# A change to a kernel

A Trainium2 kernel in raw Bass. Each change is traced through the code before it is run; then its result is given, and at the end why.

## The inputs

From the reference program:

~~~python
D_MODEL = 1024
BATCH = 1
SEQ = 256
DEPTH = 1
D_RNN = D_MODEL
RNN_BLOCKS = 16
RNN_BLOCK_W = D_RNN // RNN_BLOCKS
CONV_W = 4
LRU_C = 8.0
HEAD_DIM = 64
N_Q_HEADS = D_MODEL // HEAD_DIM
N_KV_HEADS = 4
GQA_GROUP = N_Q_HEADS // N_KV_HEADS
WINDOW = 128
ATTN_BLOCK = WINDOW
ROPE_THETA = 10000.0
Q_W = N_Q_HEADS * HEAD_DIM
KV_W = N_KV_HEADS * HEAD_DIM
D_FF = 4 * D_MODEL
PLE_DIM = 256
NORM_EPS = 1e-6
IN_WIDTHS = [D_RNN, D_RNN, Q_W, KV_W, KV_W, D_MODEL, D_MODEL]
IN_TOTAL = int(sum(IN_WIDTHS))
SPLIT_IDX = [int(v) for v in np.cumsum(IN_WIDTHS)[:-1]]
CHUNK = 64
Q_BLOCK = 128
MLA_HEADS = 8
Q_LORA = 384
KV_LORA = 256
NOPE_DIM = 64
ROPE_DIM = 32
V_DIM = 64
POOL_WIDTH = 512
POOL_WINDOWS = (2, 4, 8, 16)
N_POOL_GROUPS = len(POOL_WINDOWS)
POOL_GROUP_DIM = POOL_WIDTH // N_POOL_GROUPS
MEM_LEN = 256
MEM_HEADS = 4
MEM_HEAD_DIM = D_MODEL // MEM_HEADS
N_GROUPS = 4
EXPERTS_PER_GROUP = 8
N_EXPERTS = N_GROUPS * EXPERTS_PER_GROUP
EXPERT_FF = 256
TOP_K = 2
def setup_inputs(seed=0):
    out = dict(first_inputs(seed))
    for name, value in second_inputs(seed + 1).items():
        if name != "x":
            out[name + "_2"] = value
    return out
def setup_inputs(seed=0):
    import zlib
    import numpy as np
    out = dict(_drawn_inputs(seed))
    spreads = {}
    factors = {'g_mix': 4.034,
     'conv_b': 2.882,
     'b_rg': 8.0,
     'b_ig': 8.0,
     'q_gain': 5.504,
     'k_gain': 8.0,
     'sinks': 4.079,
     'g_ple': 8.0,
     'mix_norm_g_2': 6.359,
     'q_norm_g_2': 8.0,
     'kv_norm_g_2': 8.0,
     'xattn_norm_g_2': 8.0,
     'mem_norm_g_2': 8.0,
     'ffn_norm_g_2': 2.837,
     'b_router_group_2': 34.766,
     'b_router_expert_2': 12.628,
     'final_norm_g_2': 7.957}
    for name, (base, spread) in spreads.items():
        noise = np.random.default_rng([zlib.crc32(name.encode()), seed]).standard_normal(out[name].shape)
        drawn = base * np.exp(spread * noise) if base else spread * noise
        out[name] = __import__('jax').numpy.asarray(drawn.astype(out[name].dtype))
    for name, factor in factors.items():
        out[name] = (out[name] * factor).astype(out[name].dtype)
    return out
~~~

## The kernel

This version passes the check below. Parts that the changes do not touch are left out, as marked.

~~~python
from contextlib import ExitStack
import numpy as np
import concourse.bass as bass
from concourse import mybir
ALU = mybir.AluOpType
ACT = mybir.ActivationFunctionType
AXX = mybir.AxisListType.X
F = mybir.dt.float32
R = mybir.dt.float32r
I32 = mybir.dt.int32
S = 256
D = 1024
# ... lines 13 to 15 left out
EPS = 1e-6
# ... lines 17 to 32 left out
def constants():
    at, n = offsets(CONSTS)
    c = np.zeros((128, n), np.float32)
    c[:, at["ident"]:at["ident"] + 128] = np.eye(128, dtype=np.float32)
    q = np.arange(128)[:, None]
    k = np.arange(128)[None, :]
    m = at["mask1"]
    c[:, m:m + 128] = np.where(k <= q, 0.0, NEG)
    c[:, m + 128:m + 256] = np.where(k > q, 0.0, NEG)
    c[:, m + 256:m + 384] = np.where(k <= q, 0.0, NEG)
    m = at["mask2"]
    c[:, m:m + 128] = np.where(k // 64 <= q // 64, 0.0, NEG)
    c[:, m + 256:m + 384] = np.where(k // 64 <= q // 64, 0.0, NEG)
    inv = (np.float32(10000.0) ** (-np.arange(0, 64, 2, dtype=np.float32) / np.float32(64))).astype(np.float32)
    ang = (np.arange(S, dtype=np.float32)[:, None] * inv[None, :]).astype(np.float32)
    m = at["rope"]
    for t in range(2):
        c[:, m + 32 * t:m + 32 * t + 32] = np.cos(ang[128 * t:128 * t + 128])
        c[:, m + 64 + 32 * t:m + 96 + 32 * t] = np.sin(ang[128 * t:128 * t + 128])
    c[:, at["inv"]:at["inv"] + 16] = (
        np.float32(1.0) / (np.float32(10000.0) ** (np.arange(0, 32, 2, dtype=np.float32) / np.float32(32))))
    c[:, at["order"]:at["order"] + 4] = 4 - np.arange(4)
    c[:, at["order"] + 4:at["order"] + 36] = 32 - np.arange(32)
    for g, w in enumerate((2, 4, 8, 16)):
        c[:, at["count"] + 16 * g:at["count"] + 16 * g + 16] = 1.0 / np.minimum(np.arange(16) + 1, w)
    c[:, at["slots"]:at["slots"] + 64] = np.arange(64) + 1
    c[:, at["upper"]:at["upper"] + 128] = q < k
    c[:, at["ones"]:at["ones"] + 128] = 1.0
    for j in range(2):
        c[64 * j:64 * j + 36, at["fold"]:at["fold"] + 36] = np.eye(36, dtype=np.float32)
# ... lines 63 to 66 left out
def plan_units():
    u = []
    def mat(name, lead, k, cols, key=None):
        nk = k // 128
        for b, (c0, w) in enumerate(cols):
# ... lines 72 to 99 left out
    u += [(("w_xo_2", b, r), [("w_xo_2", (0,), 512 * r, 4, 512 * b, 512, 0)]) for r in range(2) for b in range(2)]
    u.append((("router", 0, 0), [("w_router_group_2", (0,), 0, 8, 0, 4, 0), ("w_router_expert_2", (0,), 0, 8, 0, 32, 4)]))
    for kind, p in EXPERT_ORDER:
        if kind == "in":
            for r in range(4):
                u.append((("moe_in", p, r), [(("w_exp_gate_2", "w_exp_up_2")[r // 2], 2 * p, r % 2, 2, 0, 1024, 0)]))
        else:
            for k in range(2):
                u.append((("moe_out", p, k), [("w_exp_down_2", 2 * p, k, 2, 0, 1024, 0)]))
    return u
GROUPS = ([("x", 0), ("x", 1), ("qkv", 0), ("qkv", 1), ("qkv", 2), ("g", 0), ("g", 1)] + [("gates", b) for b in range(4)] +
          [("w_rnn_proj", 0), ("w_rnn_proj", 1)] + [("w_xkv_2", b) for b in range(4)] +
          [("w_attn_proj", 0), ("w_attn_proj", 1), ("w_out", 0), ("w_out", 1)] + [("w_up", b) for b in range(8)] +
          [("p", 0), ("w_ple_proj", 0), ("w_ple_proj", 1), ("w_ple_gate", 0), ("w_ple_gate", 1)] + [("lat", b) for b in range(3)] +
          [("w_q_up_2", 0), ("w_q_up_2", 1), ("w_kv_up_2", 0), ("w_kv_up_2", 1)] + [("gates2", b) for b in range(4)] +
          [ ("w_pool_branch_2", 0), ("w_pool_branch_2", 1), ("w_attn_branch_2", 0), ("w_attn_branch_2", 1),
           ("w_mix_out_2", 0), ("w_mix_out_2", 1), ("w_xq_2", 0), ("w_xq_2", 1), ("w_xo_2", 0), ("w_xo_2", 1), ("router", 0)])
TURNS = [("x", 8), ("mem", 8), ("m", 8), ("mlp", 8), ("p", 2), ("ple", 8), ("mix2", 8), ("q", 3), ("k", 2), ("m2", 8), ("xa", 8),
         ("ffn", 8)]
SQUARES = [("x", 2), ("mem", 2), ("w_out", 4), ("mlp", 4), ("ple", 4), ("q", 2), ("k", 2), ("w_mix_out_2", 4), ("w_xo_2", 4)]
SCALES = ["x", "mlp", "ple", "mix2", "qk", "xa", "ffn"]
SEMAPHORES = (
    [f"raw_{i}" for i in (*range(NRAW), "rd", "ga", "gb", "bt", "th", "tl", "ra", "rc", "rb", "s0", "s1")] +
    ["d_x", "d_rows", "d_first", "d_const", "d_bd", "d_bcast", "d_mem", "d_pos", "d_gffn", "d_poolw", "d_p", "d_fing",
# ... lines 124 to 130 stand in the diff
     "t2_mm", "t2", "xs_mm", "xmax", "xexp", "xprob", "xt_mm", "xt", "xv_mm", "xo_hi", "xo_lo", "xs_scaled", "logits",
     "route_e", "mask_d", "xo_first", "rank_mm", "root", "sums", "flag", "rank", "weights", "xn_hi", "xn_lo",
     "sel", "cs_w", "ch_mm", "ch", "g_mm", "g_x", "rise_t", "rise_g", "ht_mm", "ht", "half_mm", "yy_hi", "yy_lo", "spread",
     "xt_sum", "h_weighted", "out_x", "out_a", "out_y"])
SEQ = S
def starts(rows):
    return offsets(rows)[0]
def build(nc, A, out):
    with ExitStack() as ctx:
        S = {k: ctx.enter_context(nc.semaphore(f"s_{k}")) for k in SEMAPHORES}
        PE, ACTE, DVE, POOL, SP = nc.tensor, nc.scalar, nc.vector, nc.gpsimd, nc.sync
        def sb(name, n, dt=F):
            return ctx.enter_context(nc.sbuf_tensor(name, [128, n], dt))
        RAW = [sb(f"raw{i}", SLOT) for i in range(NRAW)]
        X = sb("X", 2048)
        S0 = sb("S0", 2048)
        S1 = sb("S1", 2048)
        KW = sb("KW", 512)
        PC = sb("PC", 137)
        ROW = sb("ROW", 256)
        CAT, CN = offsets(CONSTS)
        CT = sb("CT", CN)
        NR = sb("NR", 128)
        SM = sb("SM", 768)
# ... lines 155 to 184 left out
        def small(n):
            o = small_at[0]
            small_at[0] += n
            assert small_at[0] <= 768, small_at
            return SM[:, o:o + n]
        units = plan_units()
        U = {key: i for i, (key, _) in enumerate(units)}
# ... lines 192 to 204 left out
        for i, (_, parts) in enumerate(units):
# ... lines 206 to 208 left out
        def shape_of(i):
            _, parts = units[i]
            return parts[0][3], sum(p[5] for p in parts)
        GN = {key: n for n, key in enumerate(GROUPS)}
        def banks_of(key):
            return (6, 7) if GN[key] % 2 else (4, 5)
        def evicted(key, n=2):
            before = [k for k in GROUPS[GN[key] % 2:GN[key]:2] if k[0] != "p"]
            return S[f"evict{GN[key] % 2}"], 2 * len(before) + n
        def freed(key):
            return evicted(key, 0)
        TB_, SQ = starts(TURNS), starts(SQUARES)
        def scaled(name):
            return S["rs"], SCALES.index(name) + 1
        gq = small(64)
        gk = small(64)
        snk = small(16)
        rb = small(36)
        ssq = {"x": small(2)}
        rsx, hrsx = small(2), small(2)
        eps, seed, unused = small(1), small(2), small(1)
        hb, sp4, sp4n, sp8n = small(16), small(8), small(8), small(8)
        nsnk, least, gffn = small(16), small(1), small(8)
# ... lines 232 to 238 stand in the diff
            ssq[name] = small(4)
        pos_i = small(2).bitcast(I32)
        posf, ang, kk_, cs = small(2), small(32), small(32), small(64)
        ssq["q"], ssq["k"] = small(2), small(2)
        mx4, dn4 = small(8), small(8)
        L = small(72)
        rs_of = {name: small(2) for name in ("mlp", "ple", "mix2", "xa", "ffn")}
        rs_of["qk"] = small(4)
        rs_of["q"], rs_of["k"] = rs_of["qk"][:, 0:2], rs_of["qk"][:, 2:4]
        s2_of = {name: small(2) for name in ("mlp", "ple", "mix2", "xa", "ffn")}
        mlp_rs2, ple_hrs, mix_hrs, xa_rs, xa_nrs = small(2), small(2), small(2), small(2), small(2)
        RSB = ROW[:, :]
        XR = v3(RA, 8, 260)
        QK = v3(RC, 2, 1024)
        KV = v3(RD, 2, 512)
        Xv = v3(X, 2, 1024)
        XC = [TMP[:, 0:256], TMP[:, 256:512]]
        T2 = TMP[:, 768:1024]
        GT_ = [TMP[:, 0:512], TMP[:, 512:1024]]
        MV = v3(RB, 2, 1024)
        TB = KW[:, 0:512].rearrange("p (f t n) -> p f t n", f=8, t=2)
        KD = v3(GA, 2, 512)
        EB = v3(RC, 2, 1024)
# ... lines 262 to 273 left out
        SC2 = 1.0 / float(np.sqrt(96.0))
# ... lines 275 to 311 left out
        def load(i):
# ... lines 313 to 329 left out
            elif m >= 0 and slot(i) == "s0":
                SP.wait_ge(S["square"], SQ["w_xo_2"] + 4)
# ... lines 332 to 366 left out
        def sp_main():
            SP.dma_start(v3(X, 2, D), A["x"][0].rearrange("(t p) d -> p t d", p=128)).then_inc(S["d_x"], 16)
# ... lines 369 to 379 left out
            for j, name in enumerate(("w_rg", "w_ig")):
# ... lines 381 to 386 left out
            for dst, src in ((gq, A["q_gain"][0]), (gk, A["k_gain"][0]), (snk, A["sinks"][0]),
# ... lines 388 to 487 left out
        def pe_row(rs, b):
            for t in range(2):
                m = PE.matmul(PB[b][:, 128 * t:128 * t + 128], rs[:, t:t + 1].to_broadcast([128, 128]), ident, start=True, stop=True,
# ... lines 491 to 635 left out
        def pe_main():
# ... lines 637 to 643 left out
            for c in range(8):
                if c >= 4:
                    PE.wait_ge(*copied(c - 4))
                for t in range(2):
                    m = PE.transpose(PB[c % 4][:, 128 * t:128 * t + 128], v3(X, 2, D)[:, t, c:1024:8], ident)
# ... lines 649 to 680 left out
            def turn_mem(*chunks):
                if chunks[0] == 0:
                    PE.wait_ge(S["mem_scaled"], 2)
                pe_turn("mem", v3(RB, 2, D), chunks, banks=(2, 3), free=lambda b: [(S["kq_T"], 6)])
# ... lines 685 to 687 left out
            def values_0():
                PE.wait_ge(S["turn_lo"], TB_["mem"] + 8)
                pe_turn_probs(0, 0, 8)
            at_proj = {(0, 0): {4 + j: (lambda j=j: pe_turn_q(j)) for j in range(4)},
                       (0, 1): {1: scores_0, 5: lambda: pe_scores(0, 1)},
                       (1, 0): {e: (lambda c=c: turn_mem(c)) for c, e in enumerate((1, 2, 4, 5))},
                       (1, 1): {e: (lambda c=c: turn_mem(4 + c)) for c, e in enumerate((1, 2, 4, 5))}}
# ... lines 695 to 702 left out
            for b in range(2):
                for r in range(2):
                    pe_tokens(("w_rnn_proj", b), r, 2, 1, 0, 512, (lambda kk: (S["y_lo"], kk // 2 + 1)) if b == 0 else None,
                              at_proj[b, r])
            for b in range(4):
                for r in range(2):
                    if b < 2:
                        pe_features(("w_xkv_2", b), r, 2, 0, turned("mem") if b == 0 else None, at_xkv[b, r])
# ... lines 711 to 715 left out
            def turn_x(name, before, chunks, free=None, **how):
                pe_turn(name, v3(X, 2, D), chunks, ready=lambda c: evicted((before, c // 4)), free=free, **how)
# ... lines 718 to 740 left out
            def turn_ple(chunks):
                pe_turn("ple", v3(X, 2, D), chunks, banks=(0, 2, 1, 3), ready=lambda c: (S["mlp_x"], 2 if c < 4 else 4),
# ... lines 743 to 746 left out
            def turn_mix2(chunks):
                pe_turn("mix2", v3(X, 2, D), chunks, ready=lambda c: (S["ple_x"], 2 if c < 4 else 4),
# ... lines 749 to 831 left out
            for t in range(2):
                PE.wait_ge(*evicted(("w_xo_2", 1), t + 1))
                for c in range(4, 8):
                    if t == 0:
                        PE.wait_ge(*ffn_turned(c - 4))
                    m = PE.transpose(PB[c % 4][:, 128 * t:128 * t + 128], v3(X, 2, D)[:, t, 128 * c:128 * c + 128], ident)
# ... lines 838 to 853 left out
            both_tiles = MK[:, 0:32].unsqueeze(1).to_broadcast([128, 2, 32])
# ... lines 855 to 870 left out
        def act_turn(name, chunks, gain, which, scale=1.0, c0=0, banks=(0, 1, 2, 3), free=None):
# ... lines 872 to 879 left out
        def act_square(name, n, junk, src):
            if SQ[name] + n:
                ACTE.wait_ge(S["square"], SQ[name] + n)
            ACTE.activation(junk, src, ACT.Square, accum_out=ssq[name][:, n:n + 1]).then_inc(S["square"], 1)
        def act_resid_squares(name, b, tiles=(0, 1)):
            for t in tiles:
                ACTE.wait_ge(*evicted((name, b), t + 1))
                j = 2 * t + b
                if SQ[name] + 2 * b + t:
                    ACTE.wait_ge(S["square"], SQ[name] + 2 * b + t)
                ACTE.activation(S0[:, 512 * j:512 * j + 512], half(X, t, b), ACT.Square,
                                accum_out=ssq[name][:, j:j + 1]).then_inc(S["square"], 1)
# ... lines 892 to 904 left out
        def act_rnn_gates(c):
# ... lines 906 to 916 left out
            if c == 0:
                ACTE.wait_ge(S["square"], 4)
# ... lines 919 to 926 left out
        def act_gelu_square(j):
# ... lines 928 to 933 left out
            else:
                ACTE.wait_ge(S["gelu"], j - 1)
            ACTE.activation(GT_[j % 2], chunk(RB, 2 * j, 2), ACT.Square, scale=float(np.sqrt(0.044715))).then_inc(S["gelu_sq"], 1)
        def act_gelu_tanh(j):
            ACTE.wait_ge(S["gelu_q"], j + 1)
            ACTE.activation(GT_[j % 2], GT_[j % 2], ACT.Tanh, scale=0.7978845608028654).then_inc(S["gelu_t"], 1)
        def act_rnn_out(j):
            ACTE.wait_ge(S["rnn_y"], j + 1)
            ACTE.activation(chunk(TH[1], 2 * j, 2), chunk(RB, 2 * j, 2), ACT.Copy).then_inc(S["y_hi"], 1)
        def act_turn_k():
            for j in range(2):
                ACTE.wait_ge(S["kq_mm"], j + 1)
                if j == 0:
                    ACTE.wait_ge(S["qk_sum"], 3)
                ACTE.activation(KT[:, 512 * j:512 * j + 512], PB[2 + j][:, :], ACT.Copy).then_inc(S["kq_T"], 1)
        def act_turn_q():
            ACTE.wait_ge(S["scan"], 8)
            for j in range(4):
                ACTE.wait_ge(S["kq_mm"], j + 3)
                ACTE.activation(S1[:, 512 * j:512 * j + 512], PB[2 + j % 2][:, :], ACT.Copy).then_inc(S["kq_T"], 1)
        def act_exps(n, *two):
            SS, w = SSV[n].rearrange("p (h n) -> p h n", h=4), W[n % 2]
            ACTE.wait_ge(S["negmax"], n + 1)
            for i in [i for x in two for i in (2 * x, 2 * x + 1)]:
                h = heads_of(n)[i]
# ... lines 959 to 965 stand in the diff
            ACTE.activation(W[n % 2]["sk"], W[n % 2]["sk"], ACT.Exp).then_inc(S["sk_exp"], 1)
        def act_probs(n, two):
            for i in (2 * two, 2 * two + 1):
                ACTE.wait_ge(S["pt_mm"], 4 * n + i + 1)
                if n not in (0, 4) or i >= 2:
                    ACTE.wait_ge(S["val_mm"], 4 * n + i - 1)
                ACTE.activation(AREA[n][i % 2], PB[(2, 0)[i % 2]][:, 0:384], ACT.Copy).then_inc(S["pt"], 1)
        def act_values(n, two, free=None):
            c = DST[n] + heads_of(n)[2 * two] // 2
            ACTE.wait_ge(S["val_mm"], 4 * n + 2 * two + 2)
            if free is not None:
                ACTE.wait_ge(*free)
            ACTE.activation(chunk(TH[1], c), PB[3][:, 0:256], ACT.Copy, scale=1.0).then_inc(S["o_hi"], 1)
        def act_m_exps(h):
            E, mm, dd = S0[:, 512 * (h % 2):512 * (h % 2) + 512], mx4[:, 2 * h:2 * h + 2], dn4[:, 2 * h:2 * h + 2]
            ACTE.wait_ge(S["xmax"], h + 1)
            if h >= 2:
                ACTE.wait_ge(S["xt_mm"], h - 1)
            for t in range(2):
                ACTE.activation(E[:, 256 * t:256 * t + 256], PB[h % 2][:, 256 * t:256 * t + 256], ACT.Exp, bias=mm[:, t:t + 1],
                                scale=xa_rs[:, t:t + 1], accum_out=dd[:, t:t + 1]).then_inc(S["xexp"], 1)
        def act_m_turn(h):
            ACTE.wait_ge(S["xt_mm"], h + 1)
            if h >= 2:
# ... lines 990 to 996 left out
        def act_main():
# ... lines 998 to 1017 left out
            act_square("x", 0, S0[:, D:2 * D], v3(X, 2, D)[:, 0, :])
# ... lines 1019 to 1022 left out
            act_square("x", 1, S0[:, D:2 * D], v3(X, 2, D)[:, 1, :])
            for b in range(2):
                for r in range(2):
                    act_unit("x", b, r)
                    if (b, r) == (0, 0):
                        ACTE.wait_ge(S["used"], 1)
                        ACTE.wait_ge(S["turn_lo"], TB_["x"] + 8)
                        ACTE.dma_start(v3(S1, 2, D), A["mem_2"][0].rearrange("(t p) d -> p t d", p=128)).then_inc(S["d_mem"], 16)
# ... lines 1031 to 1039 left out
            for c in range(8):
# ... lines 1041 to 1045 left out
                if c == 0:
                    ACTE.wait_ge(S["d_mem"], 16)
                    for t in range(2):
                        act_square("mem", t, S0[:, 0:D], v3(S1, 2, D)[:, t, :])
                if c in (2, 4, 6):
# ... lines 1051 to 1056 left out
                    if b < 2:
                        ACTE.activation(v3(GA, 2, 512, 1024 * b), QK[:, :, 512 * b:512 * b + 512], ACT.Square).then_inc(S["qk_sq"], 1)
                    else:
                        ACTE.activation(v3(KT, 2, 256), KV[:, :, 0:256], ACT.Square).then_inc(S["qk_sq"], 1)
# ... lines 1061 to 1096 left out
            ACTE.wait_ge(S["y_lo"], 4)
            ACTE.dma_start(v3(RB, 2, D), A["mem_2"][0].rearrange("(t p) d -> p t d", p=128)).then_inc(S["d_mem"], 16)
# ... lines 1099 to 1101 left out
            ACTE.wait_ge(S["mem_rs"], 1)
            for t in range(2):
                ACTE.activation(v3(RB, 2, D)[:, t, :], v3(RB, 2, D)[:, t, :], ACT.Copy, scale=mrs[:, t:t + 1]).then_inc(S["mem_scaled"], 1)
            act_turn("mem", range(4), "mem_norm_g_2", 0, banks=(2, 3), free=[(S["used"], U["gates", 3, 1] + 1)])
            act_unit("w_rnn_proj", 1, 0)
            act_turn("mem", range(4, 8), "mem_norm_g_2", 0, banks=(2, 3))
# ... lines 1108 to 1189 left out
            for n in range(4):
# ... lines 1191 to 1193 left out
                ACTE.wait_ge(S["square"], SQ["mlp"] + n)
                ACTE.activation(S0[:, 512 * j:512 * j + 512], half(X, t, h), ACT.Square,
                                accum_out=ssq["mlp"][:, j:j + 1]).then_inc(S["square"], 1)
# ... lines 1197 to 1207 left out
            for b in range(2):
                for t in range(2):
                    n = 2 * b + t
                    ACTE.wait_ge(S["ple_x"], n + 1)
                    ACTE.wait_ge(S["square"], SQ["ple"] + n)
                    j = 2 * t + b
                    ACTE.activation(S0[:, 512 * j:512 * j + 512], half(X, t, b), ACT.Square,
                                    accum_out=ssq["ple"][:, j:j + 1]).then_inc(S["square"], 1)
# ... lines 1216 to 1329 left out
                    ACTE.wait_ge(S["turn_mm"], TB_["ffn"] + c + 1)
                    ACTE.activation(chunk(S1, c), PB[c % 4][:, 0:256], ACT.Copy, scale=col("ffn_norm_g_2", c)).then_inc(S["turn_hi"], 1)
            ACTE.activation(unused, eps, ACT.Sqrt).then_inc(S["root"], 1)
            act_ffn(range(4))
            act_resid_squares("w_xo_2", 0)
            act_unit("w_xo_2", 1, 1)
            act_resid_squares("w_xo_2", 1)
            act_ffn((5, 7))
            ACTE.wait_ge(S["sums"], 1)
            act_seed(s2_of["ffn"], D)
            act_done(("router", 0), 0)
            ACTE.activation(ROW[0:100, 0:256], PB[banks_of(("router", 0))[0]][0:100, 0:256], ACT.Copy).then_inc(S["logits"], 1)
            ACTE.activation(unused, eps, ACT.Exp).then_inc(S["root"], 1)
            for i in range(2):
                ACTE.activation(UO[:, 128 * i:128 * i + 128], cst("upper", 128, 128 * i), ACT.Copy).then_inc(S["const_r"], 1)
            ACTE.wait_ge(*scaled("ffn"))
            for t in range(2):
                ACTE.activation(XN4[0][:, t], by_chunks[:, t], ACT.Copy, scale=rs_of["ffn"][:, t:t + 1]).then_inc(S["xn_hi"], 1)
            ACTE.wait_ge(S["route_e"], 1)
            ACTE.activation(eg, eg, ACT.Exp).then_inc(S["step_a"], 1)
            ACTE.wait_ge(S["route_e"], 2)
            ACTE.activation(e2, e2, ACT.Exp).then_inc(S["step_a"], 1)
        def pool_main():
            POOL.memset(ROW[:, :], 0.0).then_inc(S["zero"], 1)
            POOL.memset(RB[:, :], 0.0).then_inc(S["blocks_0"], 1)
# ... lines 1355 to 1360 stand in the diff
            POOL.memset(SEL0[:, :].bitcast(F).rearrange("p (a n) -> p a n", n=64)[:, :, CAP:64], 0.0).then_inc(S["zero"], 1)
        steps = [0]
        def dve_then(ins):
            steps[0] += 1
            ins.then_inc(S["step_d"], 1)
        def dve_after():
            DVE.wait_ge(S["step_d"], steps[0])
        def dve_lo(i):
            if i >= ROUTER:
                return
            DVE.wait_ge(S["hi"], i)
            DVE.tensor_tensor(lo_of(i), raw_of(i), hi_of(i).bitcast(F), ALU.subtract).then_inc(S["lo"], 1)
        def dve_unit(*key):
            dve_lo(U[key] + NW - 1)
        def dve_rsqrt(dst, sums, last=None):
            w = dst.shape[-1]
            v, y, t, m = NR[:, 0:w], NR[:, 40:40 + w], NR[:, 80:80 + w], NR[:, 20:22]
            at = 0
            for ss, n in sums:
                dve_then(DVE.tensor_scalar(v[:, at:at + ss.shape[-1]], ss, 1.0 / n, EPS, ALU.mult, ALU.add))
                at += ss.shape[-1]
            dve_after()
            if w == 2:
                dve_then(DVE.tensor_scalar(m, v, -0.5, None, ALU.mult))
            dve_then(DVE.tensor_scalar(t.bitcast(I32), v.bitcast(I32), 1, None, ALU.logical_shift_right))
            dve_after()
            dve_then(DVE.tensor_scalar(y.bitcast(I32), t.bitcast(I32), -1.0, float(0x5f3759df), ALU.mult, ALU.add))
            for i in range(3):
                o = dst if i == 2 else y
                dve_after()
                if w == 2:
                    for c in range(2):
                        a, g = slice(c, c + 1), y[:, c:c + 1]
                        dve_then(DVE.tensor_scalar(t[:, a], m[:, a], g, g, ALU.mult, ALU.mult))
                else:
                    dve_then(DVE.tensor_tensor(t, y, y, ALU.mult))
                    dve_after()
                    dve_then(DVE.scalar_tensor_tensor(t, t, -0.5, v, ALU.mult, ALU.mult))
                dve_after()
                ins = DVE.scalar_tensor_tensor(o, t, 1.5, y, ALU.add, ALU.mult)
                if i == 2 and last is not None:
                    ins.then_inc(S[last], 1)
                else:
                    dve_then(ins)
        def act_seed(ss, n):
            ACTE.activation(seed, ss, ACT.Sqrt, bias=eps, scale=1.0 / n).then_inc(S["root"], 1)
        def dve_rsqrt_seeded(dst, ss, n, nth):
            v, y, t, m = NR[:, 0:2], NR[:, 40:42], NR[:, 80:82], NR[:, 20:22]
            dve_then(DVE.tensor_scalar(v, ss, 1.0 / n, EPS, ALU.mult, ALU.add))
# ... lines 1410 to 1419 left out
        def dve_scale(name, ss, n, rs, also=None):
            DVE.wait_ge(S["square"], SQ[SQ_OF[name]] + dict(SQUARES)[SQ_OF[name]])
# ... lines 1422 to 1426 left out
            if also is None:
                dve_rsqrt(rs, [(ss, n)], last="rs")
                return
            dve_rsqrt(rs, [(ss, n)])
            dve_after()
            also().then_inc(S["rs"], 1)
        def dve_turn(name, chunks, gain, which, scale=1.0, c0=0, banks=(0, 1, 2, 3)):
# ... lines 1434 to 1437 left out
        def dve_conv(c):
            x, xc = XR[:, c, :], XC[c % 2]
            DVE.wait_ge(S["xc0"], c + 1)
            for j in range(1, 4):
                if j > 1:
                    dve_after()
                ins = DVE.scalar_tensor_tensor(xc, x[:, j:j + 256], col("conv_w", 8 * j + c), xc, ALU.mult, ALU.add)
                if j == 3:
                    ins.then_inc(S["xc"], 1)
                else:
                    dve_then(ins)
# ... lines 1449 to 1456 left out
        def dve_gelu_in(j):
            DVE.wait_ge(S["gelu_sq"], j + 1)
            DVE.scalar_tensor_tensor(GT_[j % 2], GT_[j % 2], 1.0, chunk(RB, 2 * j, 2), ALU.add, ALU.mult).then_inc(S["gelu_q"], 1)
        def dve_gelu_out(j):
            g = chunk(RB, 2 * j, 2)
            DVE.wait_ge(S["gelu_t"], j + 1)
            DVE.scalar_tensor_tensor(g, GT_[j % 2], 1.0, g, ALU.add, ALU.mult).then_inc(S["gelu"], 1)
        def dve_scan(j):
            u = XR[:, 2 * j:2 * j + 2, 0:256]
            if j == 0:
                DVE.wait_ge(S["rnn_root"], 1)
                DVE.wait_ge(S["rnn_u"], 8)
            dve_then(DVE.scalar_tensor_tensor(u, u, 0.5, pair(S0, j), ALU.mult, ALU.mult))
            dve_after()
            for c in (2 * j, 2 * j + 1):
                DVE.tensor_tensor_scan(XR[:, c, 0:256], chunk(S1, c), XR[:, c, 0:256], 0.0, ALU.mult, ALU.add).then_inc(S["scan"], 1)
        def dve_rnn_out(j):
            DVE.wait_ge(S["gelu"], j + 1)
            DVE.wait_ge(S["scan"], 2 * j + 2)
            g = pair(RB, j)
            DVE.scalar_tensor_tensor(g, g, 0.5, XR[:, 2 * j:2 * j + 2, 0:256], ALU.mult, ALU.mult).then_inc(S["rnn_y"], 1)
        def dve_rnn_lo(j):
            DVE.wait_ge(S["y_hi"], j + 1)
            DVE.tensor_tensor(chunk(TL[1], 2 * j, 2), chunk(RB, 2 * j, 2), chunk(TH[1], 2 * j, 2).bitcast(F),
                              ALU.subtract).then_inc(S["y_lo"], 1)
        h5 = "p t (h n) -> p t h n"
        def rope_args(n):
            if n < 2:
                return QK[:, :, 512 * n:512 * n + 512].rearrange(h5, h=8), 8, 0
            return KV[:, :, 0:256].rearrange(h5, h=4), 4, 4
        def dve_rope(n, *steps):
            src, nh, f0 = rope_args(n)
# ... lines 1489 to 1495 stand in the diff
                if n > 0:
# ... lines 1497 to 1503 stand in the diff
                    DVE.wait_ge(S["rope_d"], 4 * n + 4)
                    outs = [h[j]] if n < 2 else [KD.rearrange("p t (h c n) -> p t h c n", h=4, c=2)[:, :, :, c, 32 * j:32 * j + 32] for c in range(2)]
                    for o in outs:
                        DVE.tensor_tensor(o, tmp[2 * j], tmp[2 * j + 1], (ALU.subtract, ALU.add)[j]).then_inc(S["rope"], 1)
        def dve_masked(n, two):
            SS = SSV[n].rearrange("p (h n) -> p h n", h=4)
            if n in (2, 3) and two == 0:
                DVE.wait_ge(S["pt_mm"], 4 * (n - 2) + 4)
            if n == 4 and two == 0:
                DVE.wait_ge(S["t2"], 8)
            for i in (2 * two, 2 * two + 1):
                DVE.wait_ge(S["sc_mm"], 4 * n + i + 1)
                DVE.tensor_tensor(SS[:, i], PB[i % 2][:, 0:384], cst("mask1" if n < 4 else "mask2", 384),
                                  ALU.add).then_inc(S["sc_add"], 1)
        def dve_max(n):
            SS, w = SSV[n].rearrange("p (h n) -> p h n", h=4), W[n % 2]
            mx, nm, h0 = w["mx"], w["nm"], heads_of(n)[0]
            DVE.wait_ge(S["sc_add"], 4 * n + 4)
            dve_then(DVE.tensor_reduce(mx[:, 0:4], SS[:, :, 0:128], AXX, ALU.max))
            dve_then(DVE.tensor_reduce(mx[:, 4:8], SS[:, :, 128:384], AXX, ALU.max))
            dve_after()
            if n in (2, 3):
                DVE.wait_ge(S["prob"], 2 * (n - 2) + 2)
            if n >= 4:
                DVE.tensor_scalar(nm, mx, -SC2, None, ALU.mult).then_inc(S["negmax"], 1)
                return
            def by_tile(x, n=4):
                return x.rearrange("p (t h) -> p t h", t=2)
# ... lines 1532 to 1538 stand in the diff
            DVE.tensor_tensor(sk3, nm3, snk[:, h0:h0 + 4].unsqueeze(1).to_broadcast([128, 2, 4]), ALU.add).then_inc(S["sk"], 1)
        def dve_probs(n):
            SS, w = SSV[n].rearrange("p (h n) -> p h n", h=4), W[n % 2]
            dn = w["dn"]
            DVE.wait_ge(S["expd"], 8 * n + 8)
            if n < 4:
                DVE.wait_ge(S["sk_exp"], n + 1)
                dve_then(DVE.tensor_tensor(dn, dn, w["sk"], ALU.add))
                dve_after()
            dve_then(DVE.reciprocal(dn, dn))
            dve_after()
            for t in range(2):
                sl = SS[:, :, 0:128] if t == 0 else SS[:, :, 128:384]
                DVE.tensor_tensor(sl, sl, dn[:, 4 * t:4 * t + 4].unsqueeze(2).to_broadcast([128, 4, 128 * (t + 1)]),
                                  ALU.mult).then_inc(S["prob"], 1)
        def dve_values(n, hf_):
            c = DST[n] + heads_of(n)[2 * hf_] // 2
            DVE.wait_ge(S["o_hi"], 2 * n + hf_ + 1)
            DVE.scalar_tensor_tensor(chunk(TL[1], c), PB[3][:, 0:256], 1.0, chunk(TH[1], c).bitcast(F), ALU.mult,
                                     ALU.subtract).then_inc(S["o_lo"], 1)
        def dve_gated(key, r, b, g, into=None):
            DVE.wait_ge(S["used"], U[key, b, r] + 1)
            for t in range(2):
                o = half(g, t, b)
# ... lines 1563 to 1594 left out
        def dve_angles():
# ... lines 1596 to 1602 left out
            for j, ph in enumerate((0.25, 0.0)):
# ... lines 1604 to 1618 left out
                ins = DVE.tensor_scalar(o, o, 3.1415925, -3.1415925, ALU.min, ALU.max)
                if j == 0:
                    dve_then(ins)
                else:
                    ins.then_inc(S["cs_arg"], 1)
# ... lines 1624 to 1626 left out
        m0, m1, m2, m3 = [v3(S1, 2, 128, 256 * j).rearrange(q5, h=8) for j in range(4)]
        def dve_rope2_q():
            q4 = QM.rearrange(q5, h=8)
            c8, s8 = [x.unsqueeze(2).to_broadcast([128, 2, 8, 16]) for x in (c4, s4_)]
# ... lines 1631 to 1633 left out
            for o, x, y in ((m0, a_, c8), (m1, b_, s8), (m2, b_, c8), (m3, a_, s8)):
# ... lines 1635 to 1637 left out
            DVE.tensor_tensor(b_, m2, m3, ALU.add).then_inc(S["qrope2"], 1)
        def dve_rope2_k():
# ... lines 1640 to 1648 left out
            for t in range(2):
                DVE.tensor_scalar(KC[:, t, :, 64:96], k_[:, t].unsqueeze(1).to_broadcast([128, 8, 32]), rs_of["mix2"][:, t:t + 1], None,
# ... lines 1651 to 1686 left out
        def b3(ap, n):
            return ap.unsqueeze(2).to_broadcast([128, 2, n])
        def b8(ap):
            return ap.unsqueeze(3).to_broadcast([128, 2, 4, 8])
        def slots_of(sel, t):
            return sel[:, 512 * t:512 * t + 512].rearrange("p (e n) -> p e n", e=SET_E)[:, :, 0:CAP]
        def dve_mark(sel, t, q):
            c = 32 * t + SET_E * q
            return DVE.tensor_tensor(slots_of(sel, t),
                                     cst("slots", CAP).unsqueeze(1).to_broadcast([128, SET_E, CAP]),
                                     rank[:, c:c + SET_E].unsqueeze(2).to_broadcast([128, SET_E, CAP]), ALU.is_equal)
        def dve_route():
# ... lines 1699 to 1707 left out
            order8 = cst("order", 8, 4).unsqueeze(1).unsqueeze(1).to_broadcast([128, 2, 4, 8])
            def step(ins):
                dve_then(ins)
# ... lines 1711 to 1788 left out
        def dve_main():
# ... lines 1790 to 1793 left out
            for n, c in enumerate((4, 6, 0, 2)):
# ... lines 1795 to 1803 left out
            dve_scale("x", ssq["x"], D, rsx, lambda: DVE.tensor_scalar(hrsx, rsx, 0.5, None, ALU.mult))
# ... lines 1805 to 1823 left out
            dve_after()
            dve_then(DVE.scalar_tensor_tensor(l3, l3, 1.0, l1, ALU.add, ALU.mult))
            dve_then(DVE.tensor_scalar(l0, lam, -1.0, 0.0, ALU.mult, ALU.max))
            dve_after()
            dve_then(DVE.scalar_tensor_tensor(l3, l3, 2.0, l0, ALU.mult, ALU.add))
            dve_after()
            DVE.tensor_scalar(sp4, l3, 4.0, None, ALU.mult).then_inc(S["lam"], 1)
            DVE.tensor_scalar(sp4n, l3, -4.0, None, ALU.mult).then_inc(S["lam"], 1)
            DVE.tensor_scalar(sp8n, l3, -8.0, None, ALU.mult).then_inc(S["lam"], 1)
            DVE.tensor_scalar(hb, PC[:, PCOL["b_rg"]:PCOL["b_rg"] + 16], 0.5, None, ALU.mult).then_inc(S["lam"], 1)
            def dve_features(key, dst):
                DVE.wait_ge(S["used"], U[(*key, 1)] + 1)
                for h in range(2):
                    DVE.tensor_tensor(dst(h), v3(PB[banks_of(key)[h]], 2, 256), RSB.unsqueeze(1).to_broadcast([128, 2, 256]),
                                      ALU.mult).then_inc(evicted(key)[0], 1)
            DVE.wait_ge(S["row"], 1)
            dve_features(("x", 0), lambda h: XR[:, 2 * h:2 * h + 2, 3:259])
            dve_unit("x", 1, 0)
            dve_unit("x", 1, 1)
            dve_conv(0)
            dve_features(("x", 1), lambda h: XR[:, 4 + 2 * h:6 + 2 * h, 3:259])
            dve_conv(1)
            dve_unit("qkv", 0, 0)
            cosv, sinv = v3(CT, 2, 32, CAT["rope"]), v3(CT, 2, 32, CAT["rope"] + 64)
# ... lines 1848 to 1863 stand in the diff
                i = v3(GA, 2, 512, 1024 * b) if b < 2 else v3(KT, 2, 256)
                DVE.tensor_reduce(o, i.rearrange(h5, n=64), AXX, ALU.add).then_inc(S["qk_sum"], 1)
            for c in range(1, 8):
                dve_rnn_in(c - 1)
                if c < 7:
                    dve_conv(c + 1)
                dve_rnn_mult(c - 1)
                dve_unit(*(("qkv", c // 2, c % 2) if c < 6 else ("g", 0, c % 2)))
                if c == 2:
                    dve_rope(0, 0, 1)
                if c == 3:
                    dve_rope(0, 2, 3, 4, 5)
                if c == 4:
                    sums(0)
                    dve_rope(1, 0)
                if c == 5:
                    sums(1)
                    dve_rope(1, 1)
                if c == 6:
                    dve_rope(1, 2, 3)
                if c == 7:
                    dve_rope(1, 4, 5)
            dve_rnn_in(7)
            dve_rnn_mult(7)
# ... lines 1888 to 1899 stand in the diff
            dve_features(("g", 1), lambda h: v3(RB, 2, 256, 1024 + 512 * h))
            dve_gelu_out(0)
            dve_unit("gates", 0, 0)
            dve_gelu_in(1)
            dve_unit("gates", 0, 1)
            dve_scan(0)
            dve_gelu_out(1)
            dve_gelu_in(2)
            dve_rnn_out(0)
            dve_unit("gates", 1, 0)
            dve_gelu_in(3)
            dve_scan(1)
            dve_rnn_lo(0)
            dve_unit("gates", 1, 1)
            dve_gelu_out(2)
            dve_rnn_out(1)
            dve_unit("gates", 2, 0)
            dve_gelu_out(3)
            dve_scan(2)
            dve_rnn_lo(1)
            dve_unit("gates", 2, 1)
            dve_rnn_out(2)
            dve_unit("gates", 3, 0)
            dve_scan(3)
# ... lines 1924 to 1932 left out
            dve_turn("mem", range(4), "mem_norm_g_2", 0, banks=(2, 3))
            dve_gated("w_rnn_proj", 1, 0, GA)
            dve_unit("w_rnn_proj", 1, 0)
            dve_turn("mem", range(4, 8), "mem_norm_g_2", 0, banks=(2, 3))
# ... lines 1937 to 1972 left out
            for b in range(9):
                if b < 8:
# ... lines 1975 to 1978 left out
                    if b == 1:
                        dve_scale("mlp", ssq["w_out"], D, rs_of["mlp"],
# ... lines 1981 to 2004 left out
            dve_scale("ple", ssq["mlp"], D, rs_of["ple"], lambda: DVE.tensor_scalar(ple_hrs, rs_of["ple"], 0.5, None, ALU.mult))
# ... lines 2006 to 2020 left out
            dve_scale("mix2", ssq["ple"], D, rs_of["mix2"], lambda: DVE.tensor_scalar(mix_hrs, rs_of["mix2"], 0.5, None, ALU.mult))
# ... lines 2022 to 2030 left out
            DVE.wait_ge(S["square"], SQ["k"] + 2)
# ... lines 2032 to 2035 left out
            for name in ("q", "k"):
                dve_then(DVE.tensor_tensor(ssq[name], ssq[name], rs2, ALU.mult))
            dve_after()
            dve_rsqrt(rs_of["qk"], [(ssq["q"], 384), (ssq["k"], 256)])
            dve_after()
            DVE.tensor_tensor(v3(rs_of["qk"], 2, 2), v3(rs_of["qk"], 2, 2), rs_of["mix2"].unsqueeze(1).to_broadcast([128, 2, 2]),
# ... lines 2042 to 2099 left out
            dve_scale("xa", ssq["w_mix_out_2"], D, rs_of["xa"], xa_factors)
# ... lines 2101 to 2123 left out
            DVE.wait_ge(S["square"], SQ["w_xo_2"] + 4)
            s4 = ssq["w_xo_2"].rearrange("p (t b) -> p t b", t=2)
            DVE.tensor_tensor(s2_of["ffn"], s4[:, :, 0], s4[:, :, 1], ALU.add).then_inc(S["sums"], 1)
            DVE.wait_ge(S["sums"], 1)
            dve_rsqrt_seeded(rs_of["ffn"], s2_of["ffn"], D, 2)
# ... lines 2129 to 2133 left out
        def sparse(late):
# ... lines 2135 to 2437 left out
            def pool_sparse():
                POOL.wait_ge(S["used"], ROUTER + 1)
                POOL.memset(XG[:, 3072:3088], 0.0).then_inc(S["zero"], 1)
# ... lines 2441 to 2446 left out
        def finish(FG, done):
# ... lines 2448 to 2458 left out
            POOL.wait_ge(S["d_fing"], 16)
            POOL.wait_ge(S["out_x"], 1)
            POOL.tensor_tensor(half(S1, 0, 0), half(X, 0, 0), FG[:, 0:512], ALU.mult).then_inc(S["out_y"], 1)
# ... lines 2462 to 2469 left out
            dve_rsqrt_seeded(fr, f2, D, 5)
# ... lines 2471 to 2476 left out
            act_seed(f2, D)
# ... lines 2478 to 2492 left out
        def dense(late):
# ... lines 2494 to 2501 left out
            def pe_dense():
# ... lines 2503 to 2517 left out
                for it in range(NP):
                    if it >= 4:
                        PE.wait_ge(S["sel" if it % 2 == 0 else "g_x"], (it - 4) // 2 + (3 if it % 2 == 0 else 1))
                    for j in range(2):
                        m = PE.matmul(PB[it % 4][:, 256 * j:256 * j + 256], ident[0:32, 2 * it + j:2 * it + j + 1].to_broadcast([32, 128]),
# ... lines 2523 to 2585 left out
            def pool_dense():
                for e_ in range(NE):
                    s = GS[:, 512 * (e_ % 2):512 * (e_ % 2) + 512]
                    if e_ == 0:
                        POOL.wait_ge(S["sel"], 2 + NP // 2)
                        POOL.wait_ge(S["g_x"], NP // 2)
                    POOL.wait_ge(S["rise_g"], e_ + 1)
                    cb = CB[e_ // 8][:, 256 * (e_ % 8):256 * (e_ % 8) + 256].unsqueeze(1).to_broadcast([128, 2, 256])
                    POOL.tensor_tensor(v3(s, 2, 256), v3(s, 2, 256), cb, ALU.mult).then_inc(S["h_weighted"], 1)
# ... lines 2595 to 2637 left out
        for eng in (PE, ACTE, DVE, POOL, SP):
# ... lines 2639 to 2650 left out
def kernel(**inputs):
# ... lines 2652 to 2655 left out
    for name, a in {**inputs, "const": constants()}.items():
        a = np.ascontiguousarray(a)
        arrays[f"in_{name}"] = a
        aps[name] = nc.dram_tensor(f"in_{name}", a.shape, mybir.dt.from_np(a.dtype), kind="ExternalInput").ap()
    out = nc.dram_tensor("out_0", (1, S, D), F, kind="ExternalOutput").ap()
# ... lines 2661 to 2663 left out
~~~

## The check

Each version is built for the chip and then run in the instruction-level simulator with its race detector on. The run must end, and the outputs must be finite and agree with the reference within bounds. A version can fail by a data race, a semaphore race, a deadlock, NaN or inf, wrong values, a read of memory that it has not written, or a refusal by the build. The simulator fills memory that was never written with NaN and refuses most reads of bytes that still belong to an earlier tile.

## Change 1, to the kernel above

~~~diff
--- before.py
+++ after.py
@@ -124,7 +124,7 @@
      "d_out",
      "d_half", "hi_half", "lo_half", "xt_a", "xt_d", "zero", "blocks_0", "hi", "lo", "used", "evict0", "evict1", "turn_mm", "turn_hi", "turn_lo", "square", "rs", "row_mm", "row", "step_d", "step_a",
      "cols_mm", "cols", "lam", "lam_exp", "xr0", "mem_rs", "xc0", "xc", "gate_mm", "gate_a", "rnn_u", "rnn_m", "rnn_root",
-     "gelu_sq", "gelu_q", "gelu_t", "gelu", "scan", "rnn_y", "y_hi", "y_lo", "tables", "qk_sq", "qk_sum", "rq", "k_scaled",
+     "gelu_sq", "gelu_q", "gelu_t", "gelu", "scan", "rnn_y", "y_hi", "y_lo", "tables", "qk_sq", "qk_sum", "rq", "k_scaled", "powers",
      "rope_d", "rope", "mem_scaled", "kq_mm", "kq_T", "sc_mm", "sc_add", "negmax", "expd", "sk", "sk_exp",
      "prob", "pt_mm", "pt", "val_mm", "o_hi", "o_lo", "merged", "const_r", "hid_sq", "hid_hi", "hid_lo", "down_half",
      "mlp_x", "ple_x", "zt", "pooled", "pool_mm", "pool_hi", "pool_lo", "cs_arg", "cs", "krope2", "qrope2", "kc",
@@ -232,7 +232,7 @@
         l0, l1, l2, l3 = small(8), small(8), small(8), small(8)
         ssq["mem"] = small(2)
         mrs = small(2)
-        rqk, rq8 = small(40), small(32)
+        rqk = small(40)
         rq, rk = rqk[:, 0:32], rqk[:, 32:40]
         W = [{"mx": small(8), "nm": small(8), "dn": small(8), "sk": small(8)} for i in range(2)]
         for name in ("w_out", "mlp", "ple", "w_mix_out_2", "w_xo_2"):
@@ -959,7 +959,7 @@
                 for t in range(2):
                     sl = SS[:, i, 0:128] if t == 0 else SS[:, i, 128:384]
                     ACTE.activation(sl, sl, ACT.Exp, bias=w["nm"][:, 4 * t + i:4 * t + i + 1],
-                                    scale=SC2 if n >= 4 else rq8[:, 16 * t + h:16 * t + h + 1],
+                                    scale=SC2 if n >= 4 else rq[:, 16 * t + h:16 * t + h + 1],
                                     accum_out=w["dn"][:, 4 * t + i:4 * t + i + 1]).then_inc(S["expd"], 1)
         def act_sink(n):
             ACTE.wait_ge(S["sk"], n + 1)
@@ -1355,6 +1355,14 @@
             POOL.memset(eps, EPS).then_inc(S["zero"], 1)
             POOL.memset(least, 2.0 ** -100).then_inc(S["xr0"], 1)
             POOL.memset(XR[:, :, 0:3], 0.0).then_inc(S["xr0"], 1)
+            POOL.wait_ge(S["square"], SQ["mem"] + 2)
+            POOL.tensor_scalar(mrs, ssq["mem"], D * EPS, -0.5, ALU.add, ALU.pow).then_inc(S["powers"], 1)
+            POOL.wait_ge(S["powers"], 1)
+            POOL.tensor_scalar(mrs, mrs, float(np.sqrt(D)), None, ALU.mult).then_inc(S["mem_rs"], 1)
+            POOL.wait_ge(S["qk_sum"], 3)
+            POOL.tensor_scalar(rqk, rqk, 64 * EPS, -0.5, ALU.add, ALU.pow).then_inc(S["rq"], 1)
+            POOL.wait_ge(S["rq"], 1)
+            POOL.tensor_scalar(rk, rk, 8.0, None, ALU.mult).then_inc(S["rq"], 1)
             POOL.wait_ge(S["turn_lo"], TB_["mem"] + 8)
             POOL.memset(UP[:, :, 0:16], 0.0).then_inc(S["zt"], 1)
             POOL.wait_ge(S["used"], ROUTER)
@@ -1489,7 +1497,7 @@
             h = [src[:, :, :, 0:32], src[:, :, :, 32:64]]
             tmp = [v3(GB, 2, 32 * nh, 512 * i).rearrange(h5, h=nh) for i in range(4)]
             if 0 in steps:
-                DVE.wait_ge(S["tables"], 1)
+                DVE.wait_ge(S["tables"], 4)
                 DVE.wait_ge(S["qk_sq"], n + 1)
                 if n == 2:
                     DVE.wait_ge(S["k_scaled"], 1)
@@ -1497,7 +1505,7 @@
                     DVE.wait_ge(S["rope"], 2 * n)
             for i in steps:
                 if i < 4:
-                    tb = TB[:, f0 + i].unsqueeze(2).to_broadcast([128, 2, nh, 32])
+                    tb = TB[:, f0 + (0, 3, 1, 2)[i]].unsqueeze(2).to_broadcast([128, 2, nh, 32])
                     DVE.tensor_tensor(tmp[i], h[(0, 1, 1, 0)[i]], tb, ALU.mult).then_inc(S["rope_d"], 1)
                 else:
                     j = i - 4
@@ -1532,7 +1540,7 @@
             if n == 0:
                 DVE.wait_ge(S["rq"], 1)
             m3, nm3, sk3 = by_tile(mx), by_tile(nm), by_tile(w["sk"])
-            dve_then(DVE.scalar_tensor_tensor(m3, m3, -1.0, by_tile(rq8)[:, :, h0:h0 + 4], ALU.mult, ALU.mult))
+            dve_then(DVE.scalar_tensor_tensor(m3, m3, -1.0, by_tile(rq)[:, :, h0:h0 + 4], ALU.mult, ALU.mult))
             dve_after()
             DVE.tensor_tensor(nm3, m3, nsnk[:, h0:h0 + 4].unsqueeze(1).to_broadcast([128, 2, 4]), ALU.min).then_inc(S["negmax"], 1)
             DVE.wait_ge(S["negmax"], n + 1)
@@ -1848,16 +1856,12 @@
             DVE.wait_ge(S["d_bcast"], 80)
             DVE.wait_ge(S["d_const"], 16)
             DVE.wait_ge(S["row"], 1)
-            f = 0
-            for g in (gq, gk):
-                for tab, hf_ in ((cosv, 0), (sinv, 1), (cosv, 1), (sinv, 0)):
-                    ins = DVE.tensor_tensor(TB[:, f], tab, g[:, 32 * hf_:32 * hf_ + 32].unsqueeze(1).to_broadcast([128, 2, 32]), ALU.mult)
-                    if f == 7:
-                        ins.then_inc(S["tables"], 1)
-                    f += 1
+            for n, g in enumerate((gq, gk)):
+                for i, tab in enumerate((cosv, sinv)):
+                    halves = g.rearrange("p (f n) -> p f n", f=2).unsqueeze(2).to_broadcast([128, 2, 2, 32])
+                    DVE.tensor_tensor(TB[:, 4 * n + 2 * i:4 * n + 2 * i + 2], tab.unsqueeze(1).to_broadcast([128, 2, 2, 32]), halves,
+                                      ALU.mult).then_inc(S["tables"], 1)
             dve_then(DVE.tensor_scalar(nsnk, snk, -1.0, None, ALU.mult))
-            DVE.wait_ge(S["square"], SQ["mem"] + 2)
-            dve_rsqrt(mrs, [(ssq["mem"], D)], last="mem_rs")
             def sums(b):
                 DVE.wait_ge(S["qk_sq"], b + 1)
                 o = rq.rearrange("p (t h) -> p t h", t=2)[:, :, 8 * b:8 * b + 8] if b < 2 else rk.rearrange("p (t h) -> p t h", t=2)
@@ -1888,12 +1892,9 @@
             dve_features(("g", 0), lambda h: v3(RB, 2, 256, 512 * h))
             dve_unit("g", 1, 0)
             sums(2)
-            DVE.wait_ge(S["qk_sum"], 3)
-            dve_rsqrt(rqk, [(rqk, 64)])
-            dve_after()
-            DVE.tensor_scalar(rq8, rq, 0.125, None, ALU.mult).then_inc(S["rq"], 1)
             dve_unit("g", 1, 1)
             dve_gelu_in(0)
+            DVE.wait_ge(S["rq"], 2)
             DVE.tensor_tensor(rope_args(2)[0], rope_args(2)[0], rk.rearrange("p (t h) -> p t h", t=2).unsqueeze(3).to_broadcast([128, 2, 4, 64]),
                               ALU.mult).then_inc(S["k_scaled"], 1)
             dve_rope(2, 0, 1, 2, 3, 4, 5)
~~~

### Trace

1. Hunks in order.
 - SEMAPHORES gains `powers`.
 - `rq8` (32 columns of SM) goes; `rqk` keeps its 40.
 - `act_exps` takes its scale from `rq`.
 - `pool_main` gains four `tensor_scalar` instructions, on `mrs`, `rqk` and `rk`, with waits on `square`, `powers`, `qk_sum` and `rq`.
 - `dve_rope` waits for `tables` 4 and picks TB rows by `(0, 3, 1, 2)[i]`.
 - `dve_max` reads `rq`.
 - TB is built by 4 instructions instead of 8; the DVE `square` wait and the rsqrt of `mrs` go.
 - The rsqrt of `rqk`, its `qk_sum` wait and the `rq8` write go; `DVE.wait_ge(S["rq"], 2)` comes in before the k scaling.

2. Semaphore and space. The printed names, `powers` included, come to 138 outside the `raw_` family, which adds NRAW + 11. The Trainium skill's overview gives 256 per core; NRAW is not printed, but one extra name is small growth. The columns of SM in use shrink by 32.

3. Is the arithmetic of `rq` the same? Before, `rq` was (s/64 + EPS)^-0.5 and `rq8` was 0.125 of it. Now `rqk, 64 * EPS, -0.5, ALU.add, ALU.pow` gives (s + 64·EPS)^-0.5 = (64·(s/64 + EPS))^-0.5 = 1/8 of the old `rq`. That equals the old `rq8`, which both `act_exps` and `dve_max` want. `rk` is columns 32:40 of the same tile and is multiplied by 8.0, giving the old value. Old and new agree for q and k.

4. `mrs`: (s + 1024·EPS)^-0.5 times sqrt(1024) = 32 is (s/1024 + EPS)^-0.5. Same value as the removed rsqrt. The argument is positive, since a sum of squares plus a positive term cannot be zero, so no NaN or inf arises from the power.

5. Are the operands legal on Pool? `mrs`, `ssq["mem"]`, `rqk` and `rk` are all slices of SM in SBUF, F dtype, with immediates; no PSUM is touched. The GPSIMD page speaks of elementwise work there as slower, not refused. The Trainium skill does not say whether `pow` is accepted on that engine; this stays a small residual risk.

6. Pool sequence. First trip: `square` reaches SQ["mem"] + 2 = 4 after the two x squares and the two mem squares, each of which increments after writing its `accum_out`. Pool then writes `mrs` and raises `powers` to 1, waits for it, rescales in place and raises `mem_rs` to 1. ACT waits `mem_rs` 1 before using `mrs[:, t:t + 1]`, so it cannot see the unscaled value. The in-place read after write is held by the `powers` wait, which also meets the GPSIMD page's demand for a wait between dependent Pool instructions.

7. Second pair: `qk_sum` 3 means `sums(0)`, `sums(1)` and `sums(2)` have written columns 0:32 and 32:40 in full (8 heads per tile twice, then 4 k heads per tile). Pool raises `rq` to 1 after all 40 columns, waits, then touches only 32:40 and raises `rq` to 2. Could a reader released at 1 meet the second write? `dve_max(0)` waits `rq` 1 and reads columns 0:32 only, disjoint bytes. ACT reads `rq` behind `negmax`, raised after that. The DVE reader of `rk` waits 2. Every increment of `rq` comes from Pool, in order through its own wait, so no count is ambiguous.

8. Can Pool's new waits block something upstream? The x and mem squares need the x load, `used` 1, `turn_lo` 8 and `d_mem`; the Pool memsets printed before them (`ROW`, `RB`, `eps`, `least`, `XR`) have already been issued. `sums(2)` on DVE comes before `DVE.wait_ge(S["rq"], 2)`, with `dve_unit("g", 1, 1)` and `dve_gelu_in(0)` between, neither of which reads a Pool result. DVE no longer needs `mrs`. The next Pool wait, `turn_lo` at mem + 8, needs ACT past `mem_rs`, which Pool has by then raised. No cycle shows.

9. TB content. `tab.unsqueeze(1)` is [128,1,2,32] spread to [128,2,2,32]; `halves` is g as (f, n), unsqueezed at t, the same shape; the target `TB[:, 4n+2i:4n+2i+2]` is (f, t, n) = (2,2,32). Rows for n = 0: 0 cos·lo, 1 cos·hi, 2 sin·lo, 3 sin·hi. The old rows were cos·lo, sin·hi, cos·hi, sin·lo. The new picks are 0 → cos·lo, 3 → sin·hi, 1 → cos·hi, 2 → sin·lo, matching the old order i = 0..3. For k, f0 = 4 gives 4, 7, 5, 6, likewise right. The rank, partition plus three free dims, is the one `dve_rope` already uses for `tmp`.

10. `tables` now rises once per build instruction, 2·2 = 4, and step 0 of each `dve_rope` waits 4, so all rows are complete before the first read. Steps of later calls follow that wait on the same engine.

11. Waits lost with the removed blocks. The `square` 4 wait ordered DVE behind ACT's junk write to S0 and its read of S1. `act_rnn_gates(0)` holds `ACTE.wait_ge(S["square"], 4)`, so gate results consumed by DVE carry that order. The body of `dve_rnn_in` is left out.

12. The removed `qk_sum` 3 wait ordered DVE's reads of GA before `dve_rope(2, ...)` writes KD, which lies in GA. Is that open now? Pool waited `qk_sum` 3 before `rq`, and DVE waits `rq` 2 before k scaling and that rope, so the order passes through Pool. KT rewriting by `act_turn_k` has its own `qk_sum` 3 wait.

13. `nsnk` keeps its `dve_then`. Its reader in `dve_max` stands behind a `dve_after()` with a larger step count. NR simply has two fewer users; each remaining rsqrt writes `v` before reading it.

14. Weighing. Values match algebraically, each moved producer raises a count its reader waits for, and the lost waits are replaced. The riskiest new access is Pool's in-place rewrite of `rqk` between DVE's sums and the DVE/ACT readers, closed by `POOL.wait_ge(S["qk_sum"], 3)` and `DVE.wait_ge(S["rq"], 2)`. What remains is acceptance and accuracy of `pow` on Pool. The forecast is a pass.

Verdict before the run: it passes the check (chance of passing: 84 in 100).

### Result

The version was refused by the build.

~~~text
AssertionError: tensor_scalar on nc.gpsimd: op0=add and op1=pow must each be one of bypass, add, subtract, mult, max, min, is_equal, is_gt, is_ge, is_le, is_lt, the Pool engine's TENSOR_SCALAR op set (neuron-cc: NCC_IXCG966 "Instruction engine check failed (Pool)"; a bit-vector op pair is a Vector-engine-only form there, NCC_IBIR766). not_equal and the bit-vector ops run on nc.vector.tensor_scalar; divide, pow, mod and abs_max on neither engine's tensor_scalar
  line 2662, in kernel: build(nc, aps, out)
  line 2637, in build: pool_main()
  line 1359, in pool_main: POOL.tensor_scalar(mrs, ssq["mem"], D * EPS, -0.5, ALU.add, ALU.pow).then_inc(S["powers"], 1)
~~~

## Trying a fix

The message refuses op0=add with op1=pow in `POOL.tensor_scalar(mrs, ...)`, line 1359, added by change 1; the limit is Pool's op set, and pow is on neither engine's `tensor_scalar`. Step 5 left just this open. The `rqk` line carries the same pair and would be refused next. Moving either line to DVE would not help. The repair supplies x^-0.5 from add, mult and `tensor_tensor`. `dve_rsqrt` has the recipe; its shift is also barred on Pool, so the seed takes the bit pattern times -0.5 plus 0x5f3759df, followed by three Newton steps. This keeps both roots on Pool. Scratch is NR: Pool waits for `rs` 1, raised after DVE's x root, and DVE waits `rq` 2 before its next printed root. Each dependent Pool step needs a wait or an explicit drain; between the steps of a root it is a `powers` wait.

~~~diff
--- before.py
+++ after.py
@@ -1350,4 +1350,21 @@
             ACTE.wait_ge(S["route_e"], 2)
             ACTE.activation(e2, e2, ACT.Exp).then_inc(S["step_a"], 1)
+        powers = [0]
+        def pool_then(ins):
+            powers[0] += 1
+            ins.then_inc(S["powers"], 1)
+            POOL.wait_ge(S["powers"], powers[0])
+        def pool_rsqrt(dst, ss, plus):
+            w = dst.shape[-1]
+            v, y, t = NR[:, 0:w], NR[:, 40:40 + w], NR[:, 80:80 + w]
+            pool_then(POOL.tensor_scalar(v, ss, plus, None, ALU.add))
+            pool_then(POOL.tensor_scalar(y.bitcast(I32), v.bitcast(I32), -0.5, float(0x5f3759df), ALU.mult, ALU.add))
+            for i in range(3):
+                pool_then(POOL.tensor_tensor(t, y, y, ALU.mult))
+                pool_then(POOL.tensor_tensor(t, t, v, ALU.mult))
+                pool_then(POOL.tensor_scalar(t, t, -0.5, 1.5, ALU.mult, ALU.add))
+                if i < 2:
+                    pool_then(POOL.tensor_tensor(y, y, t, ALU.mult))
+            return POOL.tensor_tensor(dst, y, t, ALU.mult)
         def pool_main():
             POOL.memset(ROW[:, :], 0.0).then_inc(S["zero"], 1)
@@ -1357,9 +1374,9 @@
             POOL.memset(XR[:, :, 0:3], 0.0).then_inc(S["xr0"], 1)
             POOL.wait_ge(S["square"], SQ["mem"] + 2)
-            POOL.tensor_scalar(mrs, ssq["mem"], D * EPS, -0.5, ALU.add, ALU.pow).then_inc(S["powers"], 1)
-            POOL.wait_ge(S["powers"], 1)
+            POOL.wait_ge(*scaled("x"))
+            pool_then(pool_rsqrt(mrs, ssq["mem"], D * EPS))
             POOL.tensor_scalar(mrs, mrs, float(np.sqrt(D)), None, ALU.mult).then_inc(S["mem_rs"], 1)
             POOL.wait_ge(S["qk_sum"], 3)
-            POOL.tensor_scalar(rqk, rqk, 64 * EPS, -0.5, ALU.add, ALU.pow).then_inc(S["rq"], 1)
+            pool_rsqrt(rqk, rqk, 64 * EPS).then_inc(S["rq"], 1)
             POOL.wait_ge(S["rq"], 1)
             POOL.tensor_scalar(rk, rk, 8.0, None, ALU.mult).then_inc(S["rq"], 1)
~~~

Only add and mult remain in the new Pool code, both in the printed set, and three Newton steps match the old root's accuracy. NR is held by `rs` 1 before and `rq` 2 after, and no space is added; `powers` rises to 27. New risks are the int32 view in Pool's `tensor_scalar`, a left-out user of NR on another engine, and an order that the dropped DVE `square` wait had supplied, which the build refusal would have hidden. A pass is likelier than not. Chance of passing: 73 in 100.

The patched version passed the check.

The run confirms that no refused op is left and that NR, `rs` 1 and the int32 seed hold in the simulator; the patched version was not run on a chip. The patch cures the fault and keeps both roots on Pool. It gives up the two-op form for a longer chain. On the `powers` waits: the Trainium skill's GPSIMD page asks for one only where a different core wrote the partitions. No run tested leaving one out.

## Why change 1 failed

Legality of an ALU op is decided per engine and per instruction form, and the rule comes from the build's message: `ALU.add` is allowed in a Pool `tensor_scalar`, `ALU.pow` is not. Before the change these roots were made by `dve_rsqrt` on DVE, from a shift, multiplies and adds, so no power op was needed. Correct algebra and sound waits do not help an instruction that cannot be built.

On a chip. The build refuses this version, so no program exists and nothing reaches a chip.

The trace in hindsight. Step 5 went wrong. It called the acceptance of `pow` a small residual risk. It tested memory, dtype and immediates, but not the op pair against the instruction form. Step 14 named the same point and still forecast a pass.

The printed code gave reason for doubt. The body of `dve_rsqrt` is an integer shift, the constant `0x5f3759df` and three refinement rounds, and other roots are seeded from an ACT `Sqrt`. No printed line uses `ALU.pow` before the change.

Step 2 also miscounts. The printed semaphore names outside the `raw_` family, `powers` included, are 139, not 138; nothing turns on it. Step 6 overstates the GPSIMD page, which asks for a wait only where a Pool instruction reads partitions that a different core wrote; here each core reads back its own partitions.

The algebra in steps 3 and 4, the TB order in step 9 and the order through Pool in step 12 agree with the printed lines. The patched version leaves the TB rows and the `square`, `qk_sum` and `rq` waits unchanged.

To carry over. When a change brings in an ALU op, or moves one to another engine or instruction form, check it against the op set of that exact form on that engine. Where the op is refused, build the value from ops that are in the set, or compute it with a form and engine that have the op.
